# A change to a kernel

A Trainium2 kernel in raw Bass. Each change is traced through the code before it is run; then its result is given, and at the end why.

## The inputs

From the reference program:

~~~python
D_MODEL = 1024
BATCH = 1
SEQ = 1024
DEPTH = 2
DEC_BATCH = 8
DEC_SEQ = 8
PAST_LEN = 8192
PAGE_SIZE = 128
N_AB_LAYERS = (DEPTH + 1) // 2
N_CD_LAYERS = DEPTH // 2
D_A = D_MODEL // 2
CONV_A = 3
N_HEADS_B = 8
NOPE_DIM = 64
ROPE_DIM = 32
V_DIM = 64
Q_RANK = 384
KV_RANK = 256
ROPE_THETA = 10000.0
Q_BLOCK = 128
D_C = D_MODEL // 2
CONV_C = 31
D_D = D_MODEL // 2
G_D = 8
CHUNK = 128
D_FF = ((8 * D_MODEL // 3 + 255) // 256) * 256
D_IN_AB = 3 * D_A + Q_RANK + KV_RANK + ROPE_DIM
D_MIX_AB = D_A + N_HEADS_B * V_DIM
D_IN_CD = 2 * D_C + 2 * D_D
D_MIX_CD = D_C + D_D
EPS = 1e-6
NEG_INF = -1e30
SCALE_B = (NOPE_DIM + ROPE_DIM) ** -0.5
kernel_name = 'hybrid_shortconv_mla_conformer_gmlp_step'
~~~

The reference program's inputs, by name, type and shape:

~~~text
x_prompt: float32 [1, 1024, 1024]
x_sample: float32 [8, 8, 1024]
cache_ckv: float32 [1, 640, 128, 256]
cache_kpe: float32 [1, 640, 128, 32]
state_conv_a: float32 [1, 8, 2, 512]
state_conv_c: float32 [1, 8, 30, 512]
page_table: int32 [8, 64]
c_prompt: float32 [1, 1024]
c_sample: float32 [8, 1024]
w_mod: float32 [2, 1024, 6144]
b_mod: float32 [2, 6144]
norm_mix_pre: float32 [2, 1024]
norm_mix_post: float32 [2, 1024]
norm_ffn_pre: float32 [2, 1024]
norm_ffn_post: float32 [2, 1024]
w_in_ab: float32 [1, 1024, 2208]
conv_a_w: float32 [1, 3, 512]
q_norm: float32 [1, 384]
w_q_up: float32 [1, 384, 768]
kv_norm: float32 [1, 256]
w_kv_up: float32 [1, 256, 1024]
w_out_ab: float32 [1, 1024, 1024]
w_in_cd: float32 [1, 1024, 2048]
conv_c_w: float32 [1, 31, 512]
conv_c_b: float32 [1, 512]
ln_c_g: float32 [1, 512]
ln_c_b: float32 [1, 512]
ln_v_g: float32 [1, 512]
ln_v_b: float32 [1, 512]
w_spatial: float32 [1, 8, 128, 128]
b_spatial: float32 [1, 8, 128]
w_out_cd: float32 [1, 1024, 1024]
w_ffn_gate: float32 [2, 1024, 2816]
w_ffn_up: float32 [2, 1024, 2816]
w_ffn_down: float32 [2, 2816, 1024]
~~~

## The kernel

This version passes the check below. Parts that the changes do not touch are left out, as marked.

~~~python
from contextlib import ExitStack
import numpy as np
import concourse.bass as bass
from concourse import mybir
ALU = mybir.AluOpType
ACT = mybir.ActivationFunctionType
AX = mybir.AxisListType
F32 = mybir.dt.float32
F32R = mybir.dt.float32r
I32 = mybir.dt.int32
ds = bass.ds
P = 128
D = 1024
KD = D // P
NPR = 1024
NB, NT = 8, 8
NSA = NB * NT
T = NPR + NSA
Q = T // 4
DA = 512
KA = DA // P
NH, NOPE, ROPE, VD = 8, 64, 32, 64
QR, KR = 384, 256
# ... lines 24 to 54 left out
class Link:
    def __init__(self, eng, sem, base=0):
        self.eng, self.sem, self.base, self.n = eng, sem, base, 0
# ... lines 58 to 63 left out
class Core:
    def __init__(self, nc, a, o):
# ... lines 66 to 86 left out
        self.w_kv_up = a["w_kv_up"]
# ... lines 88 to 114 left out
class Stage(ExitStack):
    def __init__(self, nc):
        super().__init__()
        self.owned = []
        self.callback(self.clear, nc)
# ... lines 120 to 122 left out
def sems(nc, cm, *names):
    made = [nc.alloc_semaphore(f"{n}_{nc.next_id()}") for n in names]
    cm.owned += made
    return made
def tile(nc, cm, name, shape, dt=F32, side="left"):
# ... lines 128 to 132 left out
        ins = pe.matmul(c.ps[32 * q:32 * q + 32, bank, 0:Q], c.ones[:, 0:32], sq[:, q * Q:(q + 1) * Q],
                        start=start, stop=stop, skip_group_check=True)
# ... lines 135 to 137 left out
        ins = pe.matmul(c.ps[:, bank + q, 0:Q], c.first_rows[32 * q:32 * q + 32, :], packed[32 * q:32 * q + 32, :],
                        start=True, stop=True)
    return ins
class Stream:
    def __init__(self, c, cm, K, KM=P):
        nc = c.nc
        self.c, self.K = c, K
        self.raw = [tile(nc, cm, f"w_raw{u}", [P, K, KM]) for u in range(2)]
        self.w = [tile(nc, cm, f"w_split{u}", [P, 2, K, KM], F32R) for u in range(2)]
        self.loaded = sems(nc, cm, "w_loaded0", "w_loaded1")
        self.hi_done = sems(nc, cm, "w_hi0", "w_hi1")
        self.lo_done = sems(nc, cm, "w_lo0", "w_lo1")
        self.computed, self.emptied, self.passed = sems(nc, cm, "computed", "emptied", "passed")
    def set(self, u):
        return self.c.ps[:, 4 * u:4 * u + 4, 0:Q]
    def load(self, sp, u, turn, src, m=P):
        sp.wait_ge(self.lo_done[u], turn + 1)
        apart(sp, self.passed)
        sp.dma_start(self.raw[u][:, :, 0:m], src).then_inc(self.loaded[u], 16)
    def hi(self, act, u, turn, n, m=P):
        act.wait_ge(self.loaded[u], 16 * turn + 16)
        act.wait_ge(self.computed, n + 1)
        act.activation(self.w[u][:, 0, :, 0:m], self.raw[u][:, :, 0:m], ACT.Copy).then_inc(self.hi_done[u], 1)
# ... lines 161 to 172 left out
    def products(self, pe, u, turn, n, HS, m=P):
# ... lines 174 to 176 left out
def three_pass(pe, ps, bank, w, HS, K, col, m, k0=0, k1=None):
# ... lines 178 to 238 left out
def stage_tail(c, HS, l, w_out, spill, hid_spill, nxt, out, ring, split, w_ahead):
# ... lines 240 to 247 left out
    with Stage(nc) as cm:
        raw = ring[0]
# ... lines 250 to 288 left out
        down_hi, down_lo, downs, freed, y_set, f_squared, f_taken, turned, o_copied = sems(
# ... lines 290 to 415 left out
        def turn_out(pe, t):
# ... lines 417 to 430 left out
            ins.then_inc(turned, 1)
        def copy_out(eng, t):
            n = P if t < NTO - 1 else NSA
            eng.wait_ge(turned, t - EARLY + 1)
# ... lines 435 to 461 left out
        def _(sp):
            def early_load(t):
                u = early_raw[t]
                if t in early_wait:
                    sp.wait_ge(w_lo, early_wait[t])
                apart(sp, sp_passed)
                sp.dma_start(early_view[u].rearrange("p (k n) -> p k n", k=KD), early_src(t)).then_inc(w_in[u], 16)
            def load_parts(m):
# ... lines 470 to 473 left out
                for u in range(2):
                    if m == 0:
                        sp.wait_ge(w_lo, KD + 3 + u)
# ... lines 477 to 487 left out
            def load_down(t):
# ... lines 489 to 493 left out
                sp.dma_start(raw[t % 2][:, :], wd_d[DOWN_ROWS[t] * P:(DOWN_ROWS[t] + 1) * P, :]).then_inc(down_in[t % 2], 16)
# ... lines 495 to 503 left out
            def store_x(p, q):
# ... lines 505 to 512 left out
                sp.dma_start(spill[:, :, qs(q)], Y[:, :, qs(q)]).then_inc(x_stored, 16)
# ... lines 514 to 535 left out
            sp.dma_start(two(late_x(2)), spill[:, 4:6, qs(3)]).then_inc(late_in[0], 16)
            sp.wait_ge(y_added, 28)
            sp.dma_start(two(late_x(3)), spill[:, 6:8, qs(3)]).then_inc(late_in[1], 16)
# ... lines 539 to 568 left out
            if out:
                for r in range(2):
                    sp.dma_start(x_end[r][:, :, :], spill[:, KH * r:KH * r + KH, qs(3)]).then_inc(last_in[r], 16)
            for q in range(3):
# ... lines 573 to 577 left out
                if nxt and q == 2:
                    sp.wait_ge(a_lo, 2)
                    for i in range(2, 4):
                        sp.dma_start(two(last_x(i)), spill[:, 2 * i:2 * i + 2, qs(3)]).then_inc(last_in[i - 2], 16)
# ... lines 582 to 595 left out
        def _(pe):
            def product(n, t, q):
# ... lines 598 to 601 left out
                pe.wait_ge(w_lo, t + 1)
# ... lines 603 to 748 left out
        def _(act):
# ... lines 750 to 774 left out
            def square_x(p, q, i):
# ... lines 776 to 784 left out
                else:
# ... lines 786 to 790 left out
                    if p == 0 and m == 1:
                        act.wait_ge(w_lo, KD)
# ... lines 793 to 1042 left out
            def down_high(t):
# ... lines 1044 to 1060 left out
                act.activation(slots[DOWN_SLOT[t]][:, 0, :], raw[t % 2][:, :], ACT.Copy).then_inc(down_hi, 1)
# ... lines 1062 to 1156 left out
        def _(pool):
            def early_lo(t):
# ... lines 1159 to 1161 left out
                pool.tensor_tensor(w[:, 1, :], early_view[u], w[:, 0, :].bitcast(F32), ALU.subtract).then_inc(w_lo, 1)
# ... lines 1163 to 1191 left out
            def down_low(t):
                w = slots[DOWN_SLOT[t]]
                pool.wait_ge(down_hi, t + 1)
                pool.tensor_tensor(w[:, 1, :], raw[t % 2][:, :], w[:, 0, :].bitcast(F32), ALU.subtract).then_inc(down_lo, 1)
# ... lines 1196 to 1226 left out
            pool.sem_inc(w_lo, ready)
# ... lines 1228 to 1668 left out
        ins = pe.matmul(c.ps[CP * kk:CP * kk + CP, bank, :], c.cpad[:, k0 + kk, :], panel[:, kk, :], start=start, stop=stop,
                        skip_group_check=True)
# ... lines 1671 to 1673 left out
def stage_begin(c, X, spill, x_spilled):
    nc = c.nc
    with Stage(nc) as cm:
# ... lines 1677 to 1720 left out
        def _(sp):
# ... lines 1722 to 1742 left out
            sp.dma_start(spill[:, KS:KD, :], X[:, KS:KD, :]).then_inc(x_spilled, 16)
        @block.gpsimd
        def _(pool):
# ... lines 1746 to 1748 left out
            for u in range(2):
                pool.wait_ge(w_hi, u + 1)
                pool.tensor_tensor(c.w_front[u][:, 1, :], c.raw_front[u][:, :], c.w_front[u][:, 0, :].bitcast(F32),
                                   ALU.subtract).then_inc(w_lo, 1)
        @block.scalar
        def _(act):
# ... lines 1755 to 1782 left out
            for u in range(2):
                act.wait_ge(w_in[u], 16)
                act.activation(c.w_front[u][:, 0, :], c.raw_front[u][:, :], ACT.Copy).then_inc(w_hi, 1)
# ... lines 1786 to 1844 left out
        def _(dve):
# ... lines 1846 to 1876 left out
            for t in range(XT + 1):
                n = held(t)
                ins = dve.tensor_scalar(c.x_scale[0:n, t * P:t * P + n], c.ident[0:n, 0:n], r[0:n, t:t + 1], None, ALU.mult)
# ... lines 1880 to 1892 left out
FRONT = ([("cq", s) for s in range(3)] + [("ckv", s) for s in range(2)] + [("kpe", 0)]
         + [("gi", 0), ("xa", 0), ("gi", 1), ("xa", 1), ("go", 0), ("gi", 2), ("xa", 2), ("go", 1), ("gi", 3), ("xa", 3),
            ("go", 2), ("go", 3)])
def front_column(t):
    kind, s = FRONT[t]
# ... lines 1898 to 1904 stand in the diff
    QP = NPR - 3 * Q
    NFT = len(FRONT)
    NSL, NBK = 4, 5
    N = 4 * NFT
    NTL = NPR // P + 1
    units = [(t, q) for q in range(4) for t in range(NSL)] + [(t, q) for t in range(NSL, NFT) for q in range(4)]
    at = {u: n for n, u in enumerate(units)}
    by_act = [FRONT[t][0] not in ("xa", "go") for t, q in units]
    freed_count = [sum(b == by_act[n] for b in by_act[:n + 1]) for n in range(N)]
    p_at = sorted([4 * (i + 1) for i in range(N // 4)] + [42, 58])
# ... lines 1915 to 1917 left out
    token_at = {34 + 2 * t: t for t in range(NTL)}
    hi_after = {4: 12, 5: 13, 6: 14, 7: 15} | {t: 4 * t - 13 for t in range(8, NFT)}
    turn_at = {p + 1: i for i, p in enumerate(p_at)}
    half_at = {p_at[i - 1]: 2 * i for i in range(1, NPL)}
    load_at = {hi_after[t - 2]: t for t in range(6, NFT)}
    with Stage(nc) as cm:
        raw, w, rs = c.raw_front, c.w_front, c.x_scale
# ... lines 1925 to 1928 left out
        last = tile(nc, cm, "z_last", [P, KA, 18])
        last_t = tile(nc, cm, "z_last_t", [18, DA])
# ... lines 1931 to 1940 left out
        (w_hi, w_lo, h_made, h_hi, h_lo, s_step, computed, freed_act, freed_dve, squared, added, summed, rooted, inverse,
         normed, kpe_set, swapped, sin_set, rope_step, tok_turned, tok_copied, x_out, tables) = sems(
            nc, cm, "w_hi", "w_lo", "h_made", "h_hi", "h_lo", "s_step", "computed", "freed_act", "freed_dve", "squared",
            "added", "summed", "rooted", "inverse", "normed", "kpe_set", "swapped", "sin_set", "rope_step", "tok_turned",
            "tok_copied", "x_out", "tables")
        cm.owned.append(x_spilled)
        (p_half, p_copied, p_turned, p_summed, p_set, conv_step, last_set, last_turned, last_out, stored) = sems(
            nc, cm, "p_half", "p_copied", "p_turned", "p_summed", "p_set", "conv_step", "last_set", "last_turned",
            "last_out", "stored")
# ... lines 1950 to 1958 left out
        def square_slot(n):
            t, q = units[n]
            return 2 * q + t - 1 if n < 16 else 8 + q
        @block.sync
        def _(sp):
            def load(t):
                if t >= 4:
                    sp.wait_ge(w_lo, t - 3)
                sp.dma_start(raw[t % 2][:, :].rearrange("p (k n) -> p k n", k=KD), w_cols(w_d, front_column(t))
# ... lines 1968 to 1975 left out
            def store_tokens(t):
                sp.wait_ge(tok_copied, 2 * t + 2)
                if t < NTL - 1:
                    sp.dma_start(c.new_ckv_p[0, 0, t * P:(t + 1) * P, :], ct[t % 2][:, :]).then_inc(t_out[t % 2], 16)
                    sp.dma_start(c.new_kpe_p[0, 0, t * P:(t + 1) * P, :], kt[t % 2][:, :]).then_inc(t_out[t % 2], 16)
                else:
                    sp.dma_start(c.new_ckv_s[0].rearrange("b t r -> (b t) r"), ctok[:, :]).then_inc(t_out[t % 2], 16)
                    sp.dma_start(c.new_kpe_s[0].rearrange("b t r -> (b t) r"), kt[t % 2][0:NSA, :]).then_inc(t_out[t % 2], 16)
            sp.dma_start(tab[64:128, :], c.rope.rearrange("a r t -> (a r) t")).then_inc(tables, 16)
# ... lines 1985 to 1988 left out
            sp.dma_start(spill[:, 0:KS, :], X[:, 0:KS, :]).then_inc(x_out, 16)
            for n in range(N + 2):
                if n in half_at:
                    load_panel(half_at[n])
                if n in load_at:
                    load(load_at[n])
                if n in half_at:
# ... lines 1996 to 2001 stand in the diff
            sp.wait_ge(stored, 32)
            sp.wait_ge(x_out, 16)
            sp.wait_ge(t_out[0], 32 * 5)
            sp.wait_ge(t_out[1], 32 * 4)
        @block.tensor
        def _(pe):
            def product(n):
                t, q = units[n]
                if n >= NBK:
                    wait_free(pe, n - NBK)
                if t >= 2:
                    pe.wait_ge(w_lo, t - 1)
# ... lines 2014 to 2030 left out
            def swap(q):
# ... lines 2032 to 2036 left out
                pe.matmul(c.ps[64:96, 5, 0:Q], c.swap, kq[64:96, qs(q)], start=True, stop=True).then_inc(swapped, 1)
            def turn_tokens(t):
                n = P if t < NTL - 1 else NSA
# ... lines 2040 to 2042 left out
                else:
                    pe.wait_ge(tok_copied, 2 * t)
                for k in range(2):
                    pe.transpose(c.ps[0:n, 5, k * P:(k + 1) * P], ckv[:, k, t * P:t * P + n], c.ident)
                pe.transpose(c.ps[0:n, 5, 2 * P:2 * P + ROPE], kq[64:96, t * P:t * P + n],
                             c.ident[64:96, 64:96]).then_inc(tok_turned, 1)
# ... lines 2049 to 2054 left out
            def turn_panel(i):
# ... lines 2056 to 2058 left out
                for m in range(MW // P):
                    ins = pe.transpose(c.ps[:, 7, m * P:(m + 1) * P], c.mod_tok[:, m * P:(m + 1) * P], c.ident)
                ins.then_inc(p_turned, 1)
            for n in range(N + 2):
                if n in sum_at:
                    sum_squares(sum_at[n])
                if n in swap_at:
                    swap(swap_at[n])
                if n in token_at:
# ... lines 2068 to 2082 stand in the diff
                act.wait_ge(h_made, k + 1)
                act.activation(HS[:, 0, k, 0:Q], hr[k % 4], ACT.Identity, bias=c.mod[:, M_SHM + k, 0:1]).then_inc(h_hi, 1)
            def high(q, k):
                n = Q if q < 3 else QP
# ... lines 2087 to 2090 left out
            def to_hi(t):
# ... lines 2092 to 2094 left out
                act.activation(w[t % NSL][:, 0, :], raw[t % 2][:, :], ACT.Copy).then_inc(w_hi, 1)
            def empty(n):
                t, q = units[n]
                kind, s = FRONT[t]
                act.wait_ge(computed, n + 1)
                if kind in ("cq", "ckv"):
                    width = QR if kind == "cq" else KR
                    if s == 0:
                        dst = ss[kind == "ckv"][:, qs(q)]
# ... lines 2104 to 2111 left out
                    dst = (cq if kind == "cq" else ckv)[:, s, qs(q)]
                    act.activation(dst, bank(n), ACT.Copy).then_inc(freed_act, 1)
                elif kind == "kpe":
                    act.activation(kq[64:96, qs(q)], bank(n)[96:128], ACT.Copy).then_inc(kpe_set, 1)
# ... lines 2116 to 2131 left out
            def copy_tokens(t):
# ... lines 2133 to 2137 left out
                act.activation(dst, c.ps[0:n, 5, 0:KR], ACT.Copy).then_inc(tok_copied, 1)
                act.activation(kt[t % 2][0:n, :], c.ps[0:n, 5, KR:KR + ROPE], ACT.Copy).then_inc(tok_copied, 1)
# ... lines 2140 to 2143 left out
            act.wait_ge(x_spilled, 16)
# ... lines 2145 to 2165 left out
        def _(pool):
# ... lines 2167 to 2171 left out
            def to_lo(t):
                pool.wait_ge(w_hi, t - 1)
                pool.tensor_tensor(w[t % NSL][:, 1, :], raw[t % 2][:, :], w[t % NSL][:, 0, :].bitcast(F32), ALU.subtract
                                   ).then_inc(w_lo, 1)
            def add(n):
                t, q = units[n]
                m = square_slot(n)
                pool.wait_ge(squared, sum(FRONT[u][0] in ("cq", "ckv") for u, _ in units[:n + 1]))
# ... lines 2180 to 2196 left out
        def _(dve):
# ... lines 2198 to 2243 left out
            def conv(j):
                step = Link(dve, conv_step, STEPS * j)
                yj = ya[:, j, :]
# ... lines 2247 to 2253 left out
                dve.tensor_copy(last[:, j, 0:2], z[:, NPR - 2:NPR])
                step(dve.tensor_copy(last[:, j, 2:18].rearrange("p (b k) -> p b k", k=2), zs[:, :, 8:10]))
                dve.sem_inc(last_set, 1)
# ... lines 2257 to 2263 left out
            def empty(n):
                t, q = units[n]
# ... lines 2266 to 2272 left out
                else:
                    dve.wait_ge(conv_step, STEPS * s + STEPS)
                    dve.tensor_tensor(ya[:, s, qs(q)], bank(n), ya[:, s, qs(q)], ALU.mult).then_inc(freed_dve, 1)
# ... lines 2276 to 2282 left out
            for n in range(N + 2):
                if n < 12:
                    t, q = units[n]
                    make(q + 1, 2 * t)
# ... lines 2287 to 2292 stand in the diff
                    invert(sum_at[n])
                if n in swap_at:
                    q = swap_at[n]
                    dve.wait_ge(swapped, q + 1)
                    if q == 0:
                        dve.wait_ge(normed, 2)
                    dve.tensor_tensor(rs[64:96, qs(q)], c.ps[64:96, 5, 0:Q], tab[96:128, qs(q)], ALU.mult).then_inc(sin_set, 1)
                if n in (24, 25):
                    norm(ckv, n - 24, R_KVN, 1)
                if n in (26, 28, 30):
                    norm(cq, (n - 26) // 2, R_QN, 0)
                if n == 31:
                    dve.wait_ge(kpe_set, 4)
                    rope(dve.tensor_tensor(kq[64:96, :], kq[64:96, :], tab[64:96, :], ALU.mult))
                    dve.wait_ge(sin_set, 4)
                    rope(dve.tensor_tensor(kq[64:96, :], kq[64:96, :], rs[64:96, :], ALU.add))
                for j in range(KA):
                    if n == at[NSL + 2 + FRONT[NSL + 2:].index(("xa", j)), 3] + 1:
                        if j == 0:
                            dve.wait_ge(normed, 5)
                        conv(j)
                if n < N and not by_act[n]:
                    empty(n)
# ... lines 2316 to 2331 stand in the diff
        m = NG // NQK * G4 * ROPE
        self.later_kpe = self.queries[:, 4 * n:4 * n + m].rearrange("p (a d) -> p a d", a=NG // NQK)
        self.q_rows = tile(nc, cm, "q_rows0", [P, KR // 32 + 1, 2, NH * NT])
        self.keys = tile(nc, cm, "k_all", [P, NH * NPR])
        self.own_m = tile(nc, cm, "own_max", [P, NPAIR])
        self.own_b = tile(nc, cm, "own_bias", [P, NPAIR])
        self.sums = tile(nc, cm, "sum_all", [P, NPAIR])
        self.units_in = [nc.alloc_semaphore(f"pages_in{u}") for u in range(2)]
        self.kpe_in = nc.alloc_semaphore("first_kpe_in")
# ... lines 2341 to 2347 stand in the diff
        self.kT = self.keys[:, n:m].rearrange("p (s e j r) -> p s e j r", s=4, e=2, j=G4)
        self.later_rows = self.keys[:, m:m + (KR // 32 + 1) * 2 * NH * NT].rearrange("p (n e r) -> p n e r", e=2, r=NH * NT)
    def gather_pages(self, pool, c, out, h, e, done):
        i, n = h // NUNIT, NROWK // NUNIT
        blocks = c.cache_ckv[0].rearrange("n (h k) r -> (n h) (k r)", h=2 * NROWK)
        for s in range(n):
            j = h % NUNIT * n + s
            pool.indirect_dma_start(out[:, s * ROWK:(s + 1) * ROWK, :].rearrange("p j r -> p (j r)"), None, blocks,
                                    bass.IndirectOffsetOnAxis(c.ckv_rows[:, 2 * i + e, j:j + 1], 0)).then_inc(done, 16)
    def gather_kpe(self, pool, c, out, v, e, done):
        i, q = v // NQK, v % NQK
        blocks = c.cache_kpe[0].rearrange("n (h k) r -> (n h) (k r)", h=2 * NQK)
        pool.indirect_dma_start(out.rearrange("p a d -> p (a d)"), None, blocks,
                                bass.IndirectOffsetOnAxis(c.kpe_rows[:, 2 * i + e, q:q + 1], 0)).then_inc(done, 16)
    def turn_pages(self, dve, g, e, src):
        return dve.transpose(self.cT[g // 2 % 2][:, g % 2, e, :, :].rearrange("p j r -> p (j r)"), src.rearrange("p j r -> p (j r)"))
    def turn_kpe(self, dve, g, e, src):
        return dve.transpose(self.kT[:, g % 4, e, :, :].rearrange("p j r -> p (j r)"), src[e][:, g % (NG // NQK), :])
# ... lines 2366 to 2369 left out
def stage_attention(c, cq, ckv, kq, tab, yb, qlat, qpe, first):
# ... lines 2371 to 2374 left out
    with Stage(nc) as cm:
# ... lines 2376 to 2378 left out
        work = tile(nc, cm, "work", [P, 7 * NPR])
        st = [tile(nc, cm, f"softmax{u}", [P, 4]) for u in range(4)]
        q_sin = [work[:, u * T:(u + 1) * T] for u in range(2)]
        wq = work[:, 3 * NPR:3 * NPR + 3 * NH * P].rearrange("p (k h n) -> p k h n", k=3, h=NH)
# ... lines 2383 to 2398 stand in the diff
        heads = wkv_all.rearrange("p k (h n) -> p k h n", n=P)
        def head(u):
            return 2 * (u // (2 * NQ)) + u % 2
        def blk(u):
            return u // 2 % NQ
        def pieces(u):
            n = (blk(u) + 1) * P
            return [(a, min(a + 512, n)) for a in range(0, n, 512)]
        first_piece = [0]
        for u in range(NU):
# ... lines 2409 to 2419 stand in the diff
                load_rows(sp, first.q_rows, qlat, slice(0, 2), a, first.q_in)
            sp.wait_ge(qpe_set, 4)
            sp.dma_start(first.q_rows[:, KR // 32, :, :], qpe[:, 0:2, :, :].rearrange("p b h t -> p b (h t)")
# ... lines 2423 to 2429 stand in the diff
                                       heads[:, k, h, 0:NOPE], c.ident)
                if h % 2:
                    ins.then_inc(w_turned, 1)
            for t in range(NQ):
                if t >= 4:
                    pe.wait_ge(w_copied, t - 3)
                for k in range(2):
                    ins = pe.matmul(c.ps[:, t, :], ckv[:, k, t * P:(t + 1) * P], heads[:, k, :, NOPE:P],
                                    start=(k == 0), stop=(k == 1))
                ins.then_inc(v_made, 1)
            for i in range(NH // 2):
                pe.wait_ge(v_act, i + 1)
                pe.wait_ge(v_dve, i + 1)
                for k in range(2):
                    for q in range(2):
                        for e in range(2):
                            ins = pe.matmul(c.ps[64 * e:64 * e + 64, 2 * i + q, :], heads[:, k, 2 * i + e, 0:NOPE],
                                            ckv[:, k, q * 512:(q + 1) * 512], start=(k == 0), stop=(k == 1))
                ins.then_inc(k_made, 1)
            pe.wait_ge(wq_in, 48)
            pe.wait_ge(swap_set, 2)
            for h in range(NH):
                if h < 2:
                    pe.wait_ge(k_act, 2 * h + 2)
                    pe.wait_ge(k_dve, 2 * h + 2)
                else:
                    pe.wait_ge(q_act, h - 1)
                    pe.wait_ge(q_cos_set, h - 1)
                for k in range(3):
                    for q in range(4):
                        ins = pe.matmul(c.ps[:, 4 * (h % 2) + q, 0:Q], wq[:, k, h, :], cq[:, k, q * Q:(q + 1) * Q],
                                        start=(k == 0), stop=(k == 2))
                ins.then_inc(q_made, 1)
            def scores(u):
                h, b = head(u), blk(u)
                if u < 2:
                    pe.wait_ge(q_act, NH - 1)
# ... lines 2467 to 2469 left out
                if b == 0:
                    pe.wait_ge(q_roped, h + 1)
                    pe.wait_ge(pe_set, h + 1)
                for lo, hi in pieces(u):
                    ins = pe.matmul(sc[u % 2][:, lo:hi], qa[0:QH, h, b * P:(b + 1) * P], ka[0:QH, h, lo:hi],
                                    start=True, stop=True)
                ins.then_inc(scored, 1)
            def latents():
                pe.wait_ge(q_act, NH)
                pe.wait_ge(q_cos_set, NH)
                for k in range(2):
                    for h in range(NH):
                        ins = pe.matmul(c.ps[:, 4 + k, h * NSA:(h + 1) * NSA], wukT[h][:, k * P:(k + 1) * P],
                                        qa[0:NOPE, h, NPR:T], start=True, stop=True)
                ins.then_inc(lat_made, 1)
            def turn(u):
                pe.wait_ge(normed, u + 1)
                for j, (lo, hi) in enumerate(pieces(u)):
# ... lines 2488 to 2492 left out
                    for a in range(lo, hi, P):
                        ins = pe.transpose(c.ps[:, 4 + p % 2, a - lo:a - lo + P], pr[u % 3][:, a:a + P], c.ident)
                    ins.then_inc(turned, 1)
# ... lines 2496 to 2535 left out
        def _(act):
            for t in range(0, NQ, 2):
                act.wait_ge(v_made, t + 1)
                act.activation(va[:, t, :], c.ps[:, t, :], ACT.Copy).then_inc(v_act, 1)
            for i in range(NH // 2):
                act.wait_ge(k_made, i + 1)
                act.activation(ka[0:NOPE, 2 * i, :].rearrange("p (a n) -> p a n", a=2), c.ps[0:NOPE, 2 * i:2 * i + 2, :],
                               ACT.Copy).then_inc(k_act, 1)
            for h in range(NH):
                act.wait_ge(q_made, h + 1)
                act.activation(quads(qa[0:NOPE, h, :]), c.ps[0:NOPE, 4 * (h % 2):4 * (h % 2) + 4, 0:Q], ACT.Copy
                               ).then_inc(q_act, 1)
            def exp(u):
# ... lines 2549 to 2552 left out
                if u >= 3:
                    act.wait_ge(turned, first_piece[u - 2])
                act.activation(pr[u % 3][:, 0:n], sc[u % 2][:, 0:n], ACT.Exp, bias=st[u % 4][:, 1:2], scale=SCALE,
                               accum_out=st[u % 4][:, 2:3]).then_inc(exped, 1)
            def copy_turned(u):
                if u >= 4:
                    act.wait_ge(valued, (u - 4) // 2 + 1)
                for j, (lo, hi) in enumerate(pieces(u)):
                    p = first_piece[u] + j
                    act.wait_ge(turned, p + 1)
# ... lines 2563 to 2581 left out
        def _(dve):
            dve.wait_ge(wq_in, 48)
            r = ROPE // 2
            for j in range(2):
                dve.tensor_copy(wq[:, :, :, QH + j * r:QH + (j + 1) * r],
                                wq[:, :, :, QH - (j + 1) * r:QH - j * r]).then_inc(swap_set, 1)
            for i in range(4):
                dve.wait_ge(w_turned, i + 1)
                dve.tensor_copy((tab, kq)[i // 2][0:NOPE, i % 2 * 512:i % 2 * 512 + 512], c.ps[0:NOPE, 4 + i, :]
                                ).then_inc(w_copied, 1)
            for t in range(1, NQ, 2):
                dve.wait_ge(v_made, t + 1)
                dve.tensor_copy(va[:, t, :], c.ps[:, t, :]).then_inc(v_dve, 1)
            for i in range(NH // 2):
                dve.wait_ge(k_made, i + 1)
                dve.tensor_copy(ka[0:NOPE, 2 * i + 1, :].rearrange("p (a n) -> p a n", a=2),
                                c.ps[NOPE:P, 2 * i:2 * i + 2, :]).then_inc(k_dve, 1)
            for h in range(NH):
                dve.wait_ge(q_made, h + 1)
# ... lines 2601 to 2605 left out
                dve.tensor_tensor(quads(qa[64:96, h, :]), q[64:96], quads(tab[64:96, :]), ALU.mult).then_inc(q_cos_set, 1)
            def maxes(u):
# ... lines 2608 to 2616 left out
                dve.tensor_reduce(s[:, 0:1], sc[u % 2][:, 0:n], AX.X, ALU.max).then_inc(peaked, 1)
# ... lines 2618 to 2639 left out
            dve.wait_ge(first.kpe_in, 32)
            for g in range(2):
                if g == 0:
                    dve.wait_ge(first.units_in[0], PAGES_IN)
                for e in range(2):
                    ins = first.turn_pages(dve, g, e, first.units[0][e][:, G4 * g:G4 * g + G4, :])
                ins.then_inc(first.turned, 1)
                for e in range(2):
                    ins = first.turn_kpe(dve, g, e, [first.kpe[:, 0, :, :], first.kpe[:, 1, :, :]])
                ins.then_inc(first.kturned, 1)
        @block.gpsimd
        def _(pool):
            for h in range(NH):
                pool.tensor_copy(ka[64:96, h, :], kq[64:96, 0:NPR]).then_inc(pe_set, 1)
            pool.wait_ge(pe_set, NH)
# ... lines 2655 to 2657 left out
            pool.wait_ge(first.kpe_in, 32)
            pool.wait_ge(first.units_in[0], PAGES_IN // 2)
# ... lines 2660 to 2668 left out
            pool.wait_ge(k_made, NH // 2)
# ... lines 2670 to 2678 left out
def stage_paged(c, ckv, ctok, qlat, qpe, yb, ring, w_next, first):
# ... lines 2680 to 2687 left out
    with Stage(nc) as cm:
        last = tile(nc, cm, "pages_ckv1", [P, 2, 2 * G4, KR])
        spare = nc.alloc_sbuf_tensor_at(f"pages_ckv2_{nc.next_id()}", [P, 2, 2 * G4, KR], F32, offset=c.ring_at + 4 * 4 * KD * P)
        units = first.units + [[t[:, e, :, :] for e in range(2)] for t in (last, spare)]
# ... lines 2692 to 2706 left out
        w_hi, w_lo = sems(nc, cm, "w_hi", "w_lo")
        p_in = first.units_in + sems(nc, cm, *[f"ckv_in{u}" for u in range(2, NSETS)])
        k_in = [first.kpe_in] + sems(nc, cm, "kpe_in1")
        q_in = [first.q_in] + sems(nc, cm, "q_in1")
        turned, kturned = first.turned, first.kturned
# ... lines 2712 to 2730 left out
        def _(sp):
            def rows(i):
# ... lines 2733 to 2737 left out
                sp.dma_start(q9[u][:, NCH, :, :], qpe[:, e, :, :].rearrange("p b h t -> p b (h t)")).then_inc(q_in[u], 16)
# ... lines 2739 to 2742 left out
            sp.dma_start(wkv, c.w_kv_up[0].rearrange("(k p) n -> p k n", p=P)).then_inc(wkv_in, 16)
# ... lines 2744 to 2747 left out
        def _(pool):
            for h in range(2, H):
# ... lines 2750 to 2757 left out
                for v, e in (((1, 0), (1, 1)) if h == 2 else (((h + 1) // 2, (h + 1) % 2),)):
                    if v < NPAIR * NQK:
                        if v >= 2:
                            pool.wait_ge(kturned, (v - 1) * (NG // NQK))
                        first.gather_kpe(pool, c, pk[v % 2][e], v, e, k_in[v % 2])
            for t in range(2):
                pool.wait_ge(w_hi, t + 1)
                pool.tensor_tensor(ring[1][:, t, 1, :], ring[0][t][:, :], ring[1][:, t, 0, :].bitcast(F32), ALU.subtract
                                   ).then_inc(w_lo, 1)
        @block.tensor
        def _(pe):
            def scores(h):
                i, u = h // NH_, h % 2
                pe.wait_ge(q_in[i % 2], 272 * (i // 2) + 272)
                pe.wait_ge(turned, 2 * h + 2)
                if h >= 1:
                    pe.wait_ge(exped, h)
                for n in range(NCH + 1):
                    if n == MID and h >= 1:
                        turn_p(h - 1)
                    if n == NCH:
                        pe.wait_ge(kturned, 2 * h + 2)
# ... lines 2780 to 2878 left out
        def _(dve):
            def turn(g):
# ... lines 2881 to 2888 left out
                ins.then_inc(turned, 1)
# ... lines 2890 to 2892 left out
                ins.then_inc(kturned, 1)
# ... lines 2894 to 2955 left out
NTL = NPR // P + 1
TOKENS = [NTL - 1] + list(range(NTL - 1))
CD_UNITS = ([(kind, 0, q) for q in range(4) for kind in ("g", "a")]
# ... lines 2959 to 2962 left out
TAPS_P = (10, 11, 12, 13)
TAPS_V = tuple(CONVC - n for n in TAPS_P)
def stage_cd(c, HS, ring, w_next):
# ... lines 2966 to 2969 left out
    N = len(CD_UNITS)
# ... lines 2971 to 2987 left out
    raw, wall = ring
# ... lines 2989 to 3010 left out
    def products_by(n):
        if n < 16:
            return max(0, min(2 * TAPS_P[0], 2 * (n - 4)))
        last = len(products) - 2 * TAPS_P[3]
# ... lines 3015 to 3029 left out
    with Stage(nc) as cm:
# ... lines 3031 to 3038 left out
        last = tile(nc, cm, "glu_last", [P, KA, H0 + NSA])
        last_t = tile(nc, cm, "glu_last_t", [H0 + NSA, DA])
# ... lines 3041 to 3051 left out
        (w_hi, w_lo, computed, freed_act, freed_dve, conv_step, prod_made, pool_added, y_set, zs_set, last_set, windowed,
         s_reduced, sp_in, w_turned, w_masked, rep_made, rep_set, bias_set) = sems(
# ... lines 3054 to 3056 left out
        (v_stats, v_aggr, v_root, v_inv, v_norm, vs_step, stored, v_stored, last_turned, last_out, y_stored, cleared) = sems(
# ... lines 3058 to 3090 left out
        def _(sp):
            def load(t):
                if t >= 2:
                    sp.wait_ge(w_lo, t - 1)
# ... lines 3095 to 3099 left out
                sp.dma_start(raw[t % 2][:, :].rearrange("p (k n) -> p k n", k=KD), src).then_inc(w_in[t % 2], 16)
# ... lines 3101 to 3116 left out
            sp.wait_ge(last_out, 1)
            sp.dma_start(c.new_c_p[0, 0], last_t[0:H0, :]).then_inc(stored, 16)
            for b in range(NB):
                sp.dma_start(c.new_c_s[0, b, H0 - NT:H0, :], last_t[H0 + b * NT:H0 + (b + 1) * NT, :]).then_inc(stored, 16)
# ... lines 3121 to 3125 left out
        def _(pe):
            def weights(slot, half, k):
                return wall[:, slot, half, k * P:(k + 1) * P]
            def columns(n):
                kind, j, q = CD_UNITS[n]
                t = CD_TILES.index((kind, j))
                pe.wait_ge(w_lo, t + 1)
# ... lines 3133 to 3137 left out
            def tokens(n):
                t = CD_UNITS[n][1]
                r = rows[t]
                pe.wait_ge(w_lo, 3 * KA)
# ... lines 3142 to 3159 left out
            def turn_spatial(h):
# ... lines 3161 to 3165 left out
                ins.then_inc(w_turned, 1)
# ... lines 3167 to 3177 left out
            def turn_last():
                pe.wait_ge(last_set, KA)
# ... lines 3180 to 3182 left out
                ins.then_inc(last_turned, 1)
# ... lines 3184 to 3192 left out
            def first_tokens():
                wait_free(pe, NV - NBK)
                wait_free(pe, NV + 1 - NBK)
                pe.wait_ge(w_lo, 3 * KA - 1)
                token_half(NV, 1)
                token_half(NV + 1, 1)
                pe.wait_ge(w_lo, 3 * KA)
                token_half(NV, 0).then_inc(computed, 1)
                token_half(NV + 1, 0).then_inc(computed, 1)
            def mean(i):
# ... lines 3203 to 3207 left out
                if i == 0:
                    pe.wait_ge(last_out, 1)
# ... lines 3210 to 3253 left out
        def _(act):
            def to_hi(t):
# ... lines 3256 to 3258 left out
                act.activation(wall[:, slot(t), 0, :], raw[t % 2][:, :], ACT.Copy).then_inc(w_hi, 1)
# ... lines 3260 to 3273 left out
            def history(j):
# ... lines 3275 to 3279 left out
                act.activation(last[:, j, :], z[j][:, NPR - H0:T], ACT.Copy).then_inc(last_set, 1)
# ... lines 3281 to 3298 left out
            def normalise(i):
# ... lines 3300 to 3302 left out
                if t in (0, 1):
                    act.wait_ge(w_turned, 2)
# ... lines 3305 to 3412 left out
        def _(pool):
            def to_lo(t):
                pool.wait_ge(w_hi, t + 1)
                pool.tensor_tensor(wall[:, slot(t), 1, :], raw[t % 2][:, :], wall[:, slot(t), 0, :].bitcast(F32), ALU.subtract
                                   ).then_inc(w_lo, 1)
# ... lines 3418 to 3448 left out
            pool.sem_inc(w_lo, 2)
# ... lines 3450 to 3480 left out
        def _(dve):
# ... lines 3482 to 3531 left out
            def sample_rows():
                dve.wait_ge(v_norm, 1)
                dve.wait_ge(sp_in, 16 * (GD + 3))
                dve.tensor_tensor(vs, vn[0:NSA, NTL - 1, :], gb[:, 0, :], ALU.mult).then_inc(vs_step, 1)
                dve.wait_ge(vs_step, 1)
                dve.tensor_tensor(vs, vs, gb[:, 1, :], ALU.add).then_inc(vs_step, 1)
            def mask(h):
                dve.wait_ge(w_turned, h + 1)
# ... lines 3540 to 3555 left out
            def spatial(n):
                t = CD_UNITS[n][1]
                dve.wait_ge(computed, n + 1)
                if n == NS:
                    dve.wait_ge(y_set, 3)
                    dve.wait_ge(last_set, KA)
# ... lines 3562 to 3620 left out
            for n in range(N):
# ... lines 3622 to 3647 left out
                if n == LAST_OUT_AT:
                    dve.wait_ge(last_turned, 1)
                    dve.tensor_copy(last_t[:, :], c.ps[0:H0 + NSA, 5, 0:DA]).then_inc(last_out, 1)
# ... lines 3651 to 3670 left out
def build(nc, a, o):
    c = Core(nc, a, o)
    c.n_phys = a["cache_ckv"].shape[1]
    spill = nc.dram_tensor("x_spill", (P, KD, T), F32).ap()
    hid_spill = nc.dram_tensor("hid_spill", (2, P, 2, 2 * NFG, 2 * Q), F32).ap()
    with ExitStack() as cm:
        c.ps = cm.enter_context(nc.psum_tensor("ps", [P, 8, 512], F32))
# ... lines 3678 to 3688 left out
        c.raw_front = [tile(nc, cm, f"w_raw{u}", [P, KD * P]) for u in range(NRAW)]
        c.raw_at = nc.sbuf_base - 4 * NRAW * KD * P
        c.ident = c.cst[:, C_ID:C_ID + P]
# ... lines 3692 to 3699 left out
        ya = c.Y[:, 0:KA, :]
        cq = c.Y[:, KA:KA + 3, :]
        kq = c.Y[:, KA + 3, :]
        with ExitStack() as sc:
            ckv = tile(nc, sc, "ckv", [P, 2, T])
            ctok = tile(nc, sc, "ckv_tok_s", [NSA, KR])
            tables = ExitStack()
            with ExitStack() as fr:
                c.cpad = tile(nc, fr, "c_t", [P, KD, CP])
                c.x_scale = tile(nc, fr, "x_scale", [P, T])
# ... lines 3710 to 3723 stand in the diff
            c.ring_at = nc.sbuf_top
            stage_paged(c, ckv, ctok, qlat, qpe, yb, ring, c.w_out_ab[0], first)
        HS = tile(nc, cm, "HS", [P, 2, KD, T], F32R, side="right")
        ahead = [w_cols(c.w_in_cd[0], CD_COLUMN[kind] + P * j) for kind, j in CD_TILES[0:2]]
        stage_tail(c, HS, 0, c.w_out_ab[0], spill, hid_spill, (1, M_SCM, M_SHM), False, ring, True, ahead)
        stage_cd(c, HS, ring, c.w_out_cd[0])
        stage_tail(c, HS, 1, c.w_out_cd[0], spill, hid_spill, None, True, ring, False, None)
# ... lines 3731 to 3757 left out
OUTS = [("y_prompt", (1, NPR, D)), ("y_sample", (NB, NT, D)), ("new_a_p", (1, 1, CONVA - 1, DA)),
        ("new_ckv_p", (1, 1, NPR, KR)), ("new_kpe_p", (1, 1, NPR, ROPE)), ("new_c_p", (1, 1, CONVC - 1, DA)),
        ("new_a_s", (1, NB, CONVA - 1, DA)), ("new_ckv_s", (1, NB, NT, KR)), ("new_kpe_s", (1, NB, NT, ROPE)),
        ("new_c_s", (1, NB, CONVC - 1, DA)), ("new_v_s", (1, NB, NT, DA))]
# ... lines 3762 to 3775 left out
~~~

## The check

Each version is built for the chip and then run in the instruction-level simulator with its race detector on. The run must end, and the outputs must be finite and agree with the reference within bounds. A version can fail by a data race, a semaphore race, a deadlock, NaN or inf, wrong values, a read of memory that it has not written, or a refusal by the build. The simulator fills memory that was never written with NaN and refuses most reads of bytes that still belong to an earlier tile. The race detector takes semaphore waits and drains, with what follows from them, as order. Queue order serves between TensorE's matmuls and transposes, except in the row-tile case below; on another engine it does not order a compute instruction's write after an earlier compute instruction's read, whatever the distance. It also counts as data races, when nothing orders them, two engines on one PSUM bank and 32-partition quadrant, reads included; two matmuls from different row tiles of one tiling mode into one bank and quadrant; and two Pool instructions in which different Q7 cores both read or both write the same 16 partitions, the cores being counted from each operand's start partition. A wait on an engine's compute instruction covers its earlier compute instructions. Most reads of SBUF or PSUM bytes last written under another tensor's name are refused, padding included.

## Change 1, to the kernel above

~~~diff
--- before.py
+++ after.py
@@ -1898,7 +1898,7 @@
     if kind == "kpe":
         return DIN_AB - P
     return {"cq": 3 * DA, "ckv": 3 * DA + QR, "go": 0, "gi": DA, "xa": 2 * DA}[kind] + s * P
-def stage_front(c, HS, ya, cq, ckv, kq, tab, ctok, spill, x_spilled):
+def stage_front(c, HS, ya, cq, ckv, kq, tab, ctok, spill, x_spilled, kv_in):
     nc = c.nc
     X = c.Y
     w_d = c.w_in_ab[0]
@@ -1996,6 +1996,9 @@
                     load_panel(half_at[n] + 1)
                 if n in token_at:
                     store_tokens(token_at[n])
+            for k in range(2):
+                sp.wait_ge(w_lo, NFT - 3 + k)
+                sp.dma_start(raw[k][:, :], c.w_kv_up[0, k * P:(k + 1) * P, :]).then_inc(kv_in, 16)
             sp.wait_ge(last_out, 1)
             sp.dma_start(c.new_a_p[0, 0], last_t[0:2, :]).then_inc(stored, 16)
             sp.dma_start(c.new_a_s[0].rearrange("b k d -> (b k) d"), last_t[2:18, :]).then_inc(stored, 16)
@@ -2068,15 +2071,16 @@
                     turn_tokens(token_at[n])
                 if n in turn_at:
                     turn_panel(turn_at[n])
+                if n == N:
+                    pe.wait_ge(last_set, KA)
+                    pe.wait_ge(tok_copied, 2 * NTL)
+                    for k in range(KA):
+                        ins = pe.transpose(c.ps[0:18, 5, k * P:(k + 1) * P], last[:, k, :], c.ident)
+                    ins.then_inc(last_turned, 1)
                 if n in p_at:
                     panel(p_at.index(n))
                 if n < N:
                     product(n)
-            pe.wait_ge(last_set, KA)
-            pe.wait_ge(tok_copied, 2 * NTL)
-            for k in range(KA):
-                ins = pe.transpose(c.ps[0:18, 5, k * P:(k + 1) * P], last[:, k, :], c.ident)
-            ins.then_inc(last_turned, 1)
         @block.scalar
         def _(act):
             def first_high(k):
@@ -2287,6 +2291,9 @@
                     make(q + 1, 2 * t + 1)
                 if n == 11:
                     make_samples()
+                if n == N + 1:
+                    dve.wait_ge(last_turned, 1)
+                    dve.tensor_copy(last_t[:, :], c.ps[0:18, 5, 0:DA]).then_inc(last_out, 1)
                 if n in turn_at:
                     reduce_panel(turn_at[n])
                 if n in sum_at:
@@ -2316,16 +2323,16 @@
             dve.wait_ge(p_set, NPL)
             scale_parts(dve, c, 0, (M_GM, M_SCF, M_GF))
             scale_parts(dve, c, 1, (M_SCM, M_GM, M_SCF, M_GF))
-            dve.wait_ge(last_turned, 1)
-            dve.tensor_copy(last_t[:, :], c.ps[0:18, 5, 0:DA]).then_inc(last_out, 1)
 class FirstPages:
-    def __init__(self, c, cm):
+    def __init__(self, c, cm, kv_in):
         nc = c.nc
+        self.kv_in = kv_in
         n = 2 * G4 * KR
         self.second = tile(nc, cm, "pages_ckv0", [P, 2 * G4, KR])
         raw = nc.alloc_sbuf_tensor_at(f"pages_first_{nc.next_id()}", [P, 2 * G4, KR], F32, offset=c.raw_at)
         self.queries = tile(nc, cm, "q_all", [P, NH * T])
-        self.units = [[raw[:, :, :], self.second[:, :, :]]]
+        self.units = [[self.second[:, :, :], raw[:, :, :]]]
+        self.raw = raw
         self.units += [[self.queries[:, (2 * u + e) * n:(2 * u + e + 1) * n].rearrange("p (j r) -> p j r", r=KR) for e in range(2)]
                        for u in range(2)]
         self.kpe = tile(nc, cm, "pages_kpe0", [P, 2, NG // NQK, G4 * ROPE])
@@ -2341,7 +2348,7 @@
         self.q_in = nc.alloc_semaphore("first_q_in")
         self.turned = nc.alloc_semaphore("pages_turned")
         self.kturned = nc.alloc_semaphore("kpe_turned")
-        self.sems = [*self.units_in, self.kpe_in, self.q_in, self.turned, self.kturned]
+        self.sems = [*self.units_in, self.kpe_in, self.q_in, self.turned, self.kturned, kv_in]
         n = 2 * 2 * G4 * KR
         self.cT = [self.keys[:, 0:n].rearrange("p (s e j r) -> p s e j r", s=2, e=2, j=G4)]
         m = n + 4 * 2 * G4 * ROPE
@@ -2383,16 +2390,16 @@
         pr = [work[:, u * NPR:(u + 1) * NPR] for u in range(3)]
         pt = [work[:, (3 + u) * NPR:(4 + u) * NPR] for u in range(4)]
         wukT = [(tab, kq)[h // 4][0:NOPE, h % 4 * KR:(h % 4 + 1) * KR] for h in range(NH)]
-        (kv_in, wq_in, swap_set, w_turned, w_copied, v_made, v_act, v_dve, k_made, k_act, k_dve, pe_set, q_made, q_act,
+        (wq_in, swap_set, w_turned, w_copied, v_made, v_act, v_dve, k_made, k_act, k_dve, pe_set, q_made, q_act,
          q_sin_set, q_cos_set, q_roped, lat_made, lat_copied, qpe_set) = sems(
-            nc, cm, "kv_in", "wq_in", "swap_set", "w_turned", "w_copied", "v_made", "v_act", "v_dve", "k_made", "k_act",
+            nc, cm, "wq_in", "swap_set", "w_turned", "w_copied", "v_made", "v_act", "v_dve", "k_made", "k_act",
             "k_dve", "pe_set", "q_made", "q_act", "q_sin_set", "q_cos_set", "q_roped", "lat_made", "lat_copied", "qpe_set")
         (scored, masked, peaked, biased, exped, inverted, normed, turned, t_copied, valued, v_copied) = sems(
             nc, cm, "scored", "masked", "peaked", "biased", "exped", "inverted", "normed", "turned", "t_copied", "valued",
             "v_copied")
         block = cm.enter_context(nc.Block())
         sc = [c.ps[:, 2 * u:2 * u + 2, :].rearrange("p a n -> p (a n)") for u in range(2)]
-        wkv_all = first.second[:, :, :].rearrange("p (k j) r -> p k (j r)", k=2)
+        wkv_all = first.raw[:, :, :].rearrange("p (k j) r -> p k (j r)", k=2)
         own = c.ps[:, 0, 0:NPAIR * NSA]
         own_p = ckv[:, 0, 0:NPAIR * NSA].rearrange("p (i n) -> p i n", i=NPAIR)
         own_scored, own_step, own_exped = sems(nc, cm, "own_scored", "own_step", "own_exped")
@@ -2409,11 +2416,9 @@
             first_piece.append(first_piece[-1] + len(pieces(u)))
         @block.sync
         def _(sp):
-            sp.dma_start(wkv_all, c.w_kv_up[0].rearrange("(k p) n -> p k n", p=P)).then_inc(kv_in, 16)
             for k in range(3):
                 sp.dma_start(wq[:, k, :, 0:QH], c.w_q_up[0, k * P:(k + 1) * P, :].rearrange("p (h n) -> p h n", n=QH)
                              ).then_inc(wq_in, 16)
-            sp.wait_ge(kv_in, 16)
             sp.wait_ge(wq_in, 48)
             sp.wait_ge(lat_copied, 2)
             for a in range(4):
@@ -2423,7 +2428,7 @@
                          ).then_inc(first.q_in, 16)
         @block.tensor
         def _(pe):
-            pe.wait_ge(kv_in, 16)
+            pe.wait_ge(first.kv_in, 32)
             for h in range(NH):
                 for k in range(2):
                     ins = pe.transpose(c.ps[0:NOPE, 4 + h // 2, (h % 2) * KR + k * P:(h % 2) * KR + (k + 1) * P],
@@ -3710,14 +3715,15 @@
                 c.mod_tok = tile(nc, fr, "mod_tok", [P, MW])
                 c.w_front = [tile(nc, fr, f"w_split{u}", [P, 2, KD * P], F32R) for u in range(4)]
                 x_spilled = nc.alloc_semaphore("x_spilled")
+                kv_in = nc.alloc_semaphore("kv_in")
                 stage_begin(c, c.Y, spill, x_spilled)
                 tab = tile(nc, tables, "rope", [P, T], side="right")
                 HS = tile(nc, fr, "HS_in", [P, 2, KD, T], F32R, side="right")
-                stage_front(c, HS, ya, cq, ckv, kq, tab, ctok, spill, x_spilled)
+                stage_front(c, HS, ya, cq, ckv, kq, tab, ctok, spill, x_spilled, kv_in)
             yb = c.Y[:, KA:KD, :]
             qlat = tile(nc, sc, "q_lat", [P, 2, NB, NH, NT])
             qpe = tile(nc, sc, "q_pe", [P, NB, NH, NT])
-            first = FirstPages(c, sc)
+            first = FirstPages(c, sc, kv_in)
             stage_attention(c, cq, ckv, kq, tab, yb, qlat, qpe, first)
             tables.close()
             ring = (c.raw_front, tile(nc, cm, "w_ring", [P, 4, 2, KD * P], F32R, side="right"))
~~~

### Trace

1. The diff, hunk by hunk.
- `stage_front` takes the semaphore `kv_in`.
- SP: two DMAs of `w_kv_up` rows into `raw[0]`, `raw[1]` (`c.raw_front`), each +16 on `kv_in`, behind `w_lo`.
- PE: the four transposes of `last` into bank 5 move into the loop at `n == N`.
- DVE: the copy of bank 5 into `last_t` moves into the loop at `n == N + 1`.
- DVE: the old copy and its wait on `last_turned` go. `FirstPages` takes `kv_in`, swaps `units[0]` to `[second, raw]`, and keeps `self.raw`.
- `kv_in` joins `first.sems`.
- `stage_attention` no longer allocates `kv_in`; `wkv_all` views `first.raw` instead of `first.second`.
- SP in attention: the `wkv_all` load and `wait_ge(kv_in, 16)` go.
- PE in attention waits on `first.kv_in` at 32.
- `build` allocates `kv_in` and passes it on.

2. Numbers. FRONT has 3 + 2 + 1 + 12 = 18 entries, so NFT = 18, N = 72, NTL = 9. `p_at` holds 4, 8, ..., 72 plus 42 and 58: 20 entries, the last 72. `turn_at` ends at 73. `token_at` runs from 34 to 50.

3. Do the new DMAs overwrite `raw[k]` while it is still read? `to_lo(t)` waits `w_hi >= t - 1`, and `product` waits `w_lo >= t - 1` for t >= 2. So `to_lo(t)` brings `w_lo` to t - 1: `to_lo(2)` gives 1 and `to_lo(17)` gives 16.
- k = 0: the wait is 18 - 3 + 0 = 15, which is `to_lo(16)`. The last user of `raw[0]` is t = 16.
- k = 1: the wait is 16, which is `to_lo(17)`, the last user of `raw[1]`.
- The same formula appears in `load(t)`: `w_lo >= t - 3` for t = 18 and 19 gives 15 and 16.
- The ACT read in `to_hi(t)` comes before `to_lo(t)` through `pool.wait_ge(w_hi, t - 1)`.
Both readers are covered, and 16 is reachable. Shapes: `raw[k]` is [128, 1024]; `w_kv_up` rows hold NH * 128 = 1024 values. They match.

4. Semaphore `kv_in`. Two DMAs add 16 each, and the only wait is at the full 32, so no partial count can meet it. It is not in `cm.owned` of the front stage, so it survives into attention. `stage_front` ends without waiting on it; the DMAs touch only `raw_front` and DRAM. The removed `sp.wait_ge(kv_in, 16)` guarded no printed SP access to the weights. PE's wait at 32 orders the transposes and matmuls on `heads`.

5. The moved PE block at n = 72. It waits `last_set >= 4` and `tok_copied >= 18`.
- `conv(3)`: `FRONT[6:].index(("xa", 3))` is 9, so t = 15, and `at[15, 3]` = 16 + 11 * 4 + 3 = 63. `conv(3)` runs on DVE at n = 64.
- DVE's work up to n = 64 needs PE products below 64 and panels before 72, all issued ahead of n = 72.
- `tok_copied` reaches 18 after `turn_tokens(8)` at n = 50.
- Only `panel(19)` at 72 and `turn_panel(19)` at 73 now come after the block.
No cycle forms among the printed lines. The wait on `tok_copied` also frees bank 5 from ACT's reads. The bank of `panel` is in lines left out.

6. The moved DVE copy at n = 73. It waits `last_turned >= 1`, which PE gives at n = 72. It stands before `reduce_panel(19)`. It reads bank 5, quadrant 0, while `turn_panel` writes bank 7, a different bank. `turn_panel(18)` at n = 69 comes before the transposes on PE, and nothing there waits on this copy. SP waits `last_out` after the two new DMAs; those depend only on Pool's `w_lo`. No fault shows in this hunk.

7. Who writes the bytes of `first.raw`, and under which name? The writer and reader are now different tensors.
- Writer: `sp.dma_start(raw[k][:, :], c.w_kv_up[0, k * P:(k + 1) * P, :])`, where `raw` is `c.raw_front`, the tiles made by `tile(nc, cm, f"w_raw{u}", [P, KD * P])`.
- Reader: `wkv_all = first.raw[:, :, :]`, where `raw = nc.alloc_sbuf_tensor_at(f"pages_first_{nc.next_id()}", [P, 2 * G4, KR], F32, offset=c.raw_at)`.
- `c.raw_at = nc.sbuf_base - 4 * NRAW * KD * P` places `pages_first` at the start of the `w_raw` tiles.
- `heads` needs `n=P` with 8 heads, so each k holds 1024 values and the tensor is 2048 floats, 8192 bytes. k = 0 is bytes 0 to 4095 (`w_raw0`), k = 1 is bytes 4096 to 8191 (`w_raw1`). The values line up if the tiles are allocated upward.
The address is right, but the names differ.

8. Is anything written under `pages_first` before the first read? Before the change the removed line `sp.dma_start(wkv_all, ...)` wrote the weights through the same tensor that PE read, `pages_ckv0`. That line is gone.
- The only other writer of `pages_first` is the page gather into `units[0][1]`.
- The buffer holding the weights can be refilled only after `pool.wait_ge(k_made, NH // 2)`; the swap of `units[0]` gives `raw` the position `second` had. The gather calls are left out.
- If a gather did land first, it would destroy the weights, so it offers no rescue.
- The first PE instruction after `pe.wait_ge(first.kv_in, 32)` is the transpose of `heads[:, 0, 0, 0:NOPE]`. It reads bytes 0 to 255 of `pages_first`, last written under `w_raw0`.
The check states that most reads of bytes last written under another tensor's name are refused. This read is of such bytes, and so are the matmuls' reads of `heads`, on every schedule.

9. The swap in `units[0]`. Element 0 is now `second`, which no longer holds weights, so an early gather into it meets no PE reader. Element 1 is `raw`, which holds the weights until `k_made` reaches 4. The v matmuls and transposes on `heads` come before the last k matmul on PE, and a wait on an engine's compute instruction covers its earlier compute instructions. DVE's `turn_pages` waits `units_in[0] >= PAGES_IN` before reading either half. Space does not grow, since no tile is added.

10. Weighing. The waits on `w_lo` at 15 and 16 close the write-after-read on `raw_front`. The wait at 32 closes the semaphore question. The moved bank 5 blocks show no cycle or conflict in the printed lines; the bank of `panel` is unseen, so a conflict there remains only possible. The fault of steps 7 and 8 is certain. The forecast is that the front stage completes and the simulator refuses a read of `heads` in `stage_attention`, because it reads `pages_first` bytes that were last written as `w_raw0`.

Verdict before the run: it reads memory that it has not written, or goes out of bounds (chance of passing: 9 in 100).

### Result

The version read memory that it had not written, or went out of bounds.

~~~text
RuntimeError: Attempt to read data for sbuf tensor pages_first_3960_3961 (id: 60) accessed memory that's potentially conflicting with
  - w_raw0_59 (line 128, 
~~~

## Trying a fix

Steps 7 and 8 found this fault. The message names `pages_first_3960_3961`, id 60, as the tensor read and `w_raw0_59`, line 128, as the conflict; its end is cut. The repair must read `heads` under the `w_raw` names, for `k = 1` as for `k = 0`.

~~~diff
--- before.py
+++ after.py
@@ -2333,5 +2333,4 @@
         self.queries = tile(nc, cm, "q_all", [P, NH * T])
         self.units = [[self.second[:, :, :], raw[:, :, :]]]
-        self.raw = raw
         self.units += [[self.queries[:, (2 * u + e) * n:(2 * u + e + 1) * n].rearrange("p (j r) -> p j r", r=KR) for e in range(2)]
                        for u in range(2)]
@@ -2400,9 +2399,8 @@
         block = cm.enter_context(nc.Block())
         sc = [c.ps[:, 2 * u:2 * u + 2, :].rearrange("p a n -> p (a n)") for u in range(2)]
-        wkv_all = first.raw[:, :, :].rearrange("p (k j) r -> p k (j r)", k=2)
         own = c.ps[:, 0, 0:NPAIR * NSA]
         own_p = ckv[:, 0, 0:NPAIR * NSA].rearrange("p (i n) -> p i n", i=NPAIR)
         own_scored, own_step, own_exped = sems(nc, cm, "own_scored", "own_step", "own_exped")
-        heads = wkv_all.rearrange("p k (h n) -> p k h n", n=P)
+        heads = [c.raw_front[k][:, :].rearrange("p (h n) -> p h n", n=P) for k in range(2)]
         def head(u):
             return 2 * (u // (2 * NQ)) + u % 2
@@ -2433,5 +2431,5 @@
                 for k in range(2):
                     ins = pe.transpose(c.ps[0:NOPE, 4 + h // 2, (h % 2) * KR + k * P:(h % 2) * KR + (k + 1) * P],
-                                       heads[:, k, h, 0:NOPE], c.ident)
+                                       heads[k][:, h, 0:NOPE], c.ident)
                 if h % 2:
                     ins.then_inc(w_turned, 1)
@@ -2440,5 +2438,5 @@
                     pe.wait_ge(w_copied, t - 3)
                 for k in range(2):
-                    ins = pe.matmul(c.ps[:, t, :], ckv[:, k, t * P:(t + 1) * P], heads[:, k, :, NOPE:P],
+                    ins = pe.matmul(c.ps[:, t, :], ckv[:, k, t * P:(t + 1) * P], heads[k][:, :, NOPE:P],
                                     start=(k == 0), stop=(k == 1))
                 ins.then_inc(v_made, 1)
@@ -2449,5 +2447,5 @@
                     for q in range(2):
                         for e in range(2):
-                            ins = pe.matmul(c.ps[64 * e:64 * e + 64, 2 * i + q, :], heads[:, k, 2 * i + e, 0:NOPE],
+                            ins = pe.matmul(c.ps[64 * e:64 * e + 64, 2 * i + q, :], heads[k][:, 2 * i + e, 0:NOPE],
                                             ckv[:, k, q * 512:(q + 1) * 512], start=(k == 0), stop=(k == 1))
                 ins.then_inc(k_made, 1)
~~~

All three reads of `heads` now use the tensors that the two DMAs wrote, with the same addresses, shapes and wait at 32. No tile or count is added. The later gather writes `pages_first` over these bytes, likely only after `k_made` reaches 4, and DVE then reads it under that name. What remains is a gather call or a bank in the left-out lines that the first fault hid; a pass is likely. Chance of passing: 83 in 100.

The patched version passed the check.

The run confirms that the renamed reads of `heads` close the refusal, and that no further fault showed in the check; the patched version was not run on a chip. The patch only quiets the check: if `pages_first` starts where `w_raw0` does and the two raw tiles adjoin, the program reads the same bytes as before. It gives up no part of the change. The word "must" in the try is too strong: by the check's rule the two loads could instead have written under the name that the reads use, which was not tried. The gather's place after `k_made` remains a guess at left-out lines.

## Why change 1 failed

The deciding rule comes from the check's statement: most reads of bytes last written under another tensor's name are refused. Before the change the weights were loaded and read through `first.second`, one tensor, and the printed reader of the alias, `turn_pages`, waited for the gather on `units_in[0]`. The wait at 32 already orders the reads after both loads, so only the checker objects, provided `pages_first` starts where `w_raw0` does and the second raw tile follows 4096 bytes later, which rests on left-out lines.

The trace in hindsight. The forecast was right about the kind of fault and the two tensors. Steps 7 and 8 decided it by setting the writer's name against the reader's.

Step 7's byte layout rested on the left-out body of `tile` and the value of `NRAW`; the message confirms only the overlap with the first raw tile. Steps 8 and 9 inferred the gather's place after `pool.wait_ge(k_made, NH // 2)` from left-out lines. The trace named no second fault, and none showed. The patched version keeps the moved bank 5 blocks, the waits on `w_lo` at 15 and 16, and the swap of `units[0]`. Its pass settles the doubt of steps 5 and 10 about the bank of `panel` for the simulator only.

To carry over. When two tensors lie over the same bytes, check that every read uses the tensor name under which those bytes were last written. Correct addresses and waits do not satisfy this check.
